# Attention operands repacked so that hi and lo halves fill the full 128-row and 128-column PE array: V layout, K residual duplication, QK and AV products

A Trainium2 kernel in Tile, reviewed for correctness before it was run.

## The reference

~~~python
import jax, jax.numpy as jnp
from jax import lax
import numpy as np
D_MODEL = 1024
BATCH = 1
SEQ = 512
DEPTH = 1
CHUNK = 64
Q_BLOCK = 128
HEAD_DIM = 64
N_ATTN_HEADS = 8
D_ATTN = N_ATTN_HEADS * HEAD_DIM
N_IDX_HEADS = 8
IDX_DIM = 64
TOPK_MAX = 256
D_CONV = D_MODEL - D_ATTN
N_CONV_GROUPS = 8
CONV_WIDTH = 3
D_FF = 2816
D_PLE = 256
LN_EPS = 1e-5
DN_ALPHA = (2 * DEPTH) ** 0.25
DN_BETA = (8 * DEPTH) ** -0.25
IDX_SCALE = (N_IDX_HEADS ** -0.5) * (IDX_DIM ** -0.5)
SPLIT_SIZES = (D_ATTN, D_ATTN, D_ATTN, N_IDX_HEADS * IDX_DIM, IDX_DIM, N_IDX_HEADS, D_CONV, D_CONV, D_CONV)
D_IN = sum(SPLIT_SIZES)
kernel_name = "hybrid_dsa_shortconv_macaron_deepnorm"
def alibi_slopes():
    h = jnp.arange(1, N_ATTN_HEADS + 1, dtype=jnp.float32)
    return jnp.exp2(-8.0 * h / N_ATTN_HEADS)
def layer_norm(x, g, b):
    xf = x.astype(jnp.float32)
    mu = jnp.mean(xf, axis=-1, keepdims=True)
    xc = xf - mu
    var = jnp.mean(xc * xc, axis=-1, keepdims=True)
    y = xc * lax.rsqrt(var + LN_EPS) * g.astype(jnp.float32) + b.astype(jnp.float32)
    return y.astype(x.dtype)
def swiglu(x, wg, wu, wd):
    return (jax.nn.silu(x @ wg) * (x @ wu)) @ wd
def short_conv_mixer(bg, cg, u, conv_w):
    s = u.shape[1]
    z = cg * u
    zp = jnp.pad(z, ((0, 0), (CONV_WIDTH - 1, 0), (0, 0)))
    y = sum(conv_w[j] * zp[:, j:j + s] for j in range(CONV_WIDTH))
    return bg * y
def dsa_attention(q, k, v, q_idx, k_idx, w_idx):
    b, s = q.shape[0], q.shape[1]
    topk = min(TOPK_MAX, s // 4)
    nb = s // Q_BLOCK
    slopes = alibi_slopes()
    key_pos = jnp.arange(s)
    k_idx_f = k_idx.astype(jnp.float32)
    def block(args):
        qb, qib, wb, start = args
        q_pos = start + jnp.arange(Q_BLOCK)
        limit = (q_pos // CHUNK + 1) * CHUNK
        rel = jnp.einsum('bqhd,bsd->bqhs', qib.astype(jnp.float32), k_idx_f)
        score = jnp.einsum('bqhs,bqh->bqs', jax.nn.relu(rel), wb.astype(jnp.float32))
        admissible = key_pos[None, :] < limit[:, None]
        score = jnp.where(admissible[None], score, -jnp.inf)
        _, idx = lax.top_k(score, topk)
        valid = idx < limit[None, :, None]
        kg = jax.vmap(lambda kb, ib: kb[ib])(k, idx)
        vg = jax.vmap(lambda vb, ib: vb[ib])(v, idx)
        logits = jnp.einsum('bqhd,bqkhd->bhqk', qb, kg).astype(jnp.float32) * (HEAD_DIM ** -0.5)
        dist = jnp.abs(q_pos[None, :, None] - idx).astype(jnp.float32)
        logits = logits - slopes[None, :, None, None] * dist[:, None]
        logits = jnp.where(valid[:, None], logits, -jnp.inf)
        probs = jax.nn.softmax(logits, axis=-1).astype(v.dtype)
        return jnp.einsum('bhqk,bqkhd->bqhd', probs, vg)
    def to_blocks(a):
        return a.reshape(b, nb, Q_BLOCK, *a.shape[2:]).swapaxes(0, 1)
    starts = jnp.arange(nb) * Q_BLOCK
    out = lax.map(block, (to_blocks(q), to_blocks(q_idx), to_blocks(w_idx), starts))
    return out.swapaxes(0, 1).reshape(b, s, N_ATTN_HEADS * HEAD_DIM)
def setup_inputs(seed: int = 0) -> dict:
    key = jax.random.key(seed)
    ks = jax.random.split(key, 24)
    f32 = jnp.float32
    def nrm(k, shape, scale):
        return jax.random.normal(k, shape, f32) * scale
    x = nrm(ks[0], (BATCH, SEQ, D_MODEL), 1.0)
    p = nrm(ks[1], (DEPTH, BATCH, SEQ, D_PLE), 1.0)
    w_in = nrm(ks[2], (DEPTH, D_MODEL, D_IN), D_MODEL ** -0.5)
    w_in = w_in.at[:, :, 2 * D_ATTN:3 * D_ATTN].multiply(DN_BETA)
    return {
        "x": x,
        "p": p,
        "ln1_g": 1.0 + nrm(ks[3], (DEPTH, D_MODEL), 0.02),
        "ln1_b": nrm(ks[4], (DEPTH, D_MODEL), 0.02),
        "ffn1_wg": nrm(ks[5], (DEPTH, D_MODEL, D_FF), D_MODEL ** -0.5),
        "ffn1_wu": nrm(ks[6], (DEPTH, D_MODEL, D_FF), DN_BETA * D_MODEL ** -0.5),
        "ffn1_wd": nrm(ks[7], (DEPTH, D_FF, D_MODEL), DN_BETA * D_FF ** -0.5),
        "w_in": w_in,
        "conv_w": nrm(ks[8], (DEPTH, CONV_WIDTH, D_CONV), CONV_WIDTH ** -0.5),
        "w_out": nrm(ks[9], (DEPTH, D_MODEL, D_MODEL), DN_BETA * D_MODEL ** -0.5),
        "ln2_g": 1.0 + nrm(ks[10], (DEPTH, D_MODEL), 0.02),
        "ln2_b": nrm(ks[11], (DEPTH, D_MODEL), 0.02),
        "ffn2_wg": nrm(ks[12], (DEPTH, D_MODEL, D_FF), D_MODEL ** -0.5),
        "ffn2_wu": nrm(ks[13], (DEPTH, D_MODEL, D_FF), DN_BETA * D_MODEL ** -0.5),
        "ffn2_wd": nrm(ks[14], (DEPTH, D_FF, D_MODEL), DN_BETA * D_FF ** -0.5),
        "ln3_g": 1.0 + nrm(ks[15], (DEPTH, D_MODEL), 0.02),
        "ln3_b": nrm(ks[16], (DEPTH, D_MODEL), 0.02),
        "ple_gate_w": nrm(ks[17], (DEPTH, D_MODEL, D_MODEL), D_MODEL ** -0.5),
        "ple_proj_w": nrm(ks[18], (DEPTH, D_PLE, D_MODEL), D_PLE ** -0.5),
    }
def reference(x, p, ln1_g, ln1_b, ffn1_wg, ffn1_wu, ffn1_wd, w_in, conv_w, w_out,
              ln2_g, ln2_b, ffn2_wg, ffn2_wu, ffn2_wd, ln3_g, ln3_b, ple_gate_w, ple_proj_w):
    b, s, _ = x.shape
    split_points = list(np.cumsum(SPLIT_SIZES)[:-1])
    for i in range(DEPTH):
        x = layer_norm(DN_ALPHA * x + 0.5 * swiglu(x, ffn1_wg[i], ffn1_wu[i], ffn1_wd[i]), ln1_g[i], ln1_b[i])
        h = x @ w_in[i]
        q, k, v, qi, ki, wi, bg, cg, u = jnp.split(h, split_points, axis=-1)
        attn = dsa_attention(
            q.reshape(b, s, N_ATTN_HEADS, HEAD_DIM),
            k.reshape(b, s, N_ATTN_HEADS, HEAD_DIM),
            v.reshape(b, s, N_ATTN_HEADS, HEAD_DIM),
            qi.reshape(b, s, N_IDX_HEADS, IDX_DIM),
            ki,
            wi * IDX_SCALE,
        )
        conv = short_conv_mixer(bg, cg, u, conv_w[i])
        mix = jnp.concatenate([attn, conv], axis=-1) @ w_out[i]
        x = layer_norm(DN_ALPHA * x + mix, ln2_g[i], ln2_b[i])
        x = layer_norm(DN_ALPHA * x + 0.5 * swiglu(x, ffn2_wg[i], ffn2_wu[i], ffn2_wd[i]), ln3_g[i], ln3_b[i])
        x = x + jax.nn.sigmoid(x @ ple_gate_w[i]) * (p[i] @ ple_proj_w[i])
    return x
_drawn_inputs = setup_inputs
def setup_inputs(seed=0):
    import zlib
    import numpy as np
    out = dict(_drawn_inputs(seed))
    spreads = {}
    factors = {'ln2_g': 9.08, 'ln2_b': 8.765, 'ln3_g': 9.19, 'ln3_b': 9.186}
    for name, (base, spread) in spreads.items():
        noise = np.random.default_rng([zlib.crc32(name.encode()), seed]).standard_normal(out[name].shape)
        drawn = base * np.exp(spread * noise) if base else spread * noise
        out[name] = __import__('jax').numpy.asarray(drawn.astype(out[name].dtype))
    for name, factor in factors.items():
        out[name] = (out[name] * factor).astype(out[name].dtype)
    return out
~~~

## The kernel before

This version passed the check below.

~~~python
from contextlib import ExitStack
import concourse.bass as bass
import concourse.tile as tile
from concourse import mybir
from concourse._compat import with_exitstack
F32 = mybir.dt.float32
F32R = mybir.dt.float32r
AF = mybir.ActivationFunctionType
ALU = mybir.AluOpType
P = 128
S = 512
D = 1024
F = 2816
NTB = S // P
NDC = D // P
NH = 8
HD = 64
TOPK = min(256, S // 4)
LN_EPS = 1e-5
ALPHA = 2.0 ** 0.25
IDX_SCALE = (8 ** -0.5) * (64 ** -0.5)
C_Q, C_K, C_V, C_QI, C_KI, C_WI, C_BG, C_CG, C_U = 0, 512, 1024, 1536, 2048, 2112, 2120, 2632, 3144
BIG = 1.0e30
NEG = -1.0e38
REPL = -3.0e38
NPAGES = 38
WSTEPS = (1, 2, 1)
BANKS = ((0, 1), (4, 5), (6,), (7, 2, 3))
AHEAD = 25
AHEAD_N = 150
AHEAD2 = 400
AHEAD_D1 = 125
AHEAD_D2 = 0
NEMB = 2
AHEAD_P = 150
NV = 1
NQK = 3
NCH = 20
NPRE = 1
AHEAD_V = 100
AHEAD_I = 100
AHEAD_C = 50
AHEAD_Q = 50
AHEAD_O = 0
AHEAD_O2 = 75
OB = ("fill", "all", "all", "all")
AHEAD_G = 200
NWARM = 3
AHEAD_F1 = 100
AHEAD_F2 = 50
GROUPS1 = (4, 4, 4, 4, 6)
GROUPS2 = (4, 4, 4, 4, 6)
NPLAIN1 = 2
NPLAIN2 = 2
PASSES = ((0, 0), (0, 1), (1, 0))
TOFF = (0, 128, 384, 768, 1280)
@with_exitstack
def layer_kernel(ctx: ExitStack, tc: tile.TileContext, x, ln1_g, ln1_b, ffn1_wg, ffn1_wu, ffn1_wd, w_in,
                 conv_w, w_out, ln2_g, ln2_b, ffn2_wg, ffn2_wu, ffn2_wd, ln3_g, ln3_b, ple_gate_w, ple_proj_w, x_t, p_t, out):
    nc = tc.nc
    sb = ctx.enter_context(tc.tile_pool(name="sb", bufs=1))
    pp = ctx.enter_context(tc.tile_pool(name="pp", bufs=1, space=bass.MemoryType.PSUM))
    x, out = x[0], out[0]
    w_in, w_out = w_in[0], w_out[0]
    counts = {}
    def count(kind):
        counts[kind] = counts.get(kind, 0) + 1
        return counts[kind] - 1
    def ring(kind, n, shape, dt=F32):
        i = count(kind)
        return sb.tile(shape, dt, tag=f"{kind}{i % n}", name=f"{kind}_{i}")
    free_pages = list(range(NPAGES))
    owner = {}
    def page(shape, dt=F32R):
        i = free_pages.pop(0)
        t = sb.tile(shape, dt, tag=f"pg{i}", name=f"pg{i}_{count('pg')}")
        owner[id(t)] = (i, t)
        return t
    def free(*tiles):
        for t in tiles:
            free_pages.append(owner.pop(id(t))[0])
    GROUPS = {"all": (0, 1, 2, 3, 4, 5, 6, 7), "main": (0, 1, 2, 3), "sc": (4, 5, 6, 7),
              "fill": BANKS[0], "qk": BANKS[1], "av": BANKS[2], "pt": BANKS[3]}
    def bank(group):
        g = GROUPS[group]
        return pp.tile([P, 512], F32, tag=f"bk{g[count('bank' + group) % len(g)]}", name=f"bk_{count('bank')}")
    ident = sb.tile([P, P], F32, name="ident")
    nc.gpsimd.memset(ident, 0.0)
    nc.gpsimd.affine_select(out=ident, in_=ident, compare_op=ALU.not_equal, fill=1.0, base=0,
                            pattern=[[-1, P]], channel_multiplier=1)
    mhalf = sb.tile([P, 1], F32, name="mhalf")
    nc.gpsimd.memset(mhalf, -0.5)
    def split(hi, lo, src):
        nc.scalar.copy(hi, src)
        nc.vector.tensor_sub(lo, src, hi.bitcast(F32))
    def unit(src, shape, ahead=AHEAD):
        with tc.high_priority(offset=ahead):
            r = page(shape, F32)
            nc.sync.dma_start(r, src)
            hi, lo = page(shape), page(shape)
            split(hi, lo, r)
            free(r)
        return hi, lo
    def rows(w, r0, n):
        return w[r0:r0 + n * P].rearrange("(c p) n -> p c n", p=P)
    def mm(ps, pairs, first=True, last=True):
        n = len(pairs)
        for i, (st, mv) in enumerate(pairs):
            for k, (a, b) in enumerate(PASSES):
                nc.tensor.matmul(ps, lhsT=st[a], rhs=mv[b], start=first and i == 0 and k == 0,
                                 stop=last and i == n - 1 and k == 2)
    nat = [sb.tile([P, D], F32, tag=f"nat{t}", name=f"nat{t}") for t in range(NTB)]
    def new_xT():
        i = count("xT")
        return [sb.tile([P, NDC, S], F32R, tag=f"xT{k}", name=f"xT{k}_{i}") for k in range(2)]
    def transpose_tb(xT, t, group):
        for h in range(2):
            ps = bank(group)
            for c in range(4):
                nc.tensor.transpose(ps[:, c * P:(c + 1) * P], nat[t][:, (4 * h + c) * P:(4 * h + c + 1) * P], ident)
            dst = [xT[k][:, 4 * h:4 * h + 4, t * P:(t + 1) * P] for k in range(2)]
            split(dst[0], dst[1], ps.rearrange("p (c n) -> p c n", n=P))
    def bcast(src):
        t = page([P, D], F32)
        with tc.high_priority(offset=AHEAD):
            nc.sync.dma_start(t, bass.AP(tensor=src.tensor, offset=src.offset, ap=[[0, P], [1, D]]))
        return t
    def ln_tb(r, stats, g, b):
        mv = ring("mv", 4, [P, 4])
        nc.vector.bn_aggr(mv[:, 0:2], stats.rearrange("p a b -> p (a b)"))
        nc.vector.tensor_scalar(mv[:, 2:3], mv[:, 1:2], LN_EPS / ALPHA ** 2, None, op0=ALU.add)
        nc.gpsimd.tensor_tensor(mv[:, 3:4], mv[:, 2:3], mhalf, op=ALU.pow)
        nc.vector.scalar_tensor_tensor(r, r, mv[:, 0:1], g, op0=ALU.subtract, op1=ALU.mult)
        nc.vector.scalar_tensor_tensor(r, r, mv[:, 3:4], b, op0=ALU.mult, op1=ALU.add)
    def ts(t):
        return slice(t * P, (t + 1) * P)
    def both(tile2, *idx):
        return tuple(tile2[(slice(None), k) + idx] for k in range(2))
    class Quarters:
        def __init__(self):
            i = count("xT")
            self.big = [sb.tile([P, 4, 4, 256], F32R, tag=f"xT{k}", name=f"xq{k}_{i}") for k in range(2)]
            self.q, self.raw, self.pages = {}, {}, []
        def slot(self, name):
            if name in ("B11", "B21", "B22", "T1"):
                i = ("B11", "B21", "B22", "T1").index(name)
                self.q[name] = [self.big[k][:, i] for k in range(2)]
            else:
                self.q[name] = [page([P, 4, 256]) for k in range(2)]
                if name != "B12":
                    self.pages += self.q[name]
            return self.q[name]
        def block(self, t, group):
            n, at = t // 2, slice((t % 2) * P, (t % 2 + 1) * P)
            todo = []
            for h in range(2):
                if t % 2 == 0:
                    self.raw[h, n] = page([P, 4, 256], F32)
                    self.slot(f"B{h + 1}{n + 1}")
                ps = bank(group)
                for c in range(4):
                    nc.tensor.transpose(ps[:, c * P:(c + 1) * P], nat[t][:, (4 * h + c) * P:(4 * h + c + 1) * P], ident)
                p3 = ps.rearrange("p (c n) -> p c n", n=P)
                q = self.q[f"B{h + 1}{n + 1}"]
                nc.scalar.copy(q[0][:, :, at], p3)
                todo.append((self.raw[h, n][:, :, at], p3, nc.vector.tensor_sub(q[1][:, :, at], p3, q[0][:, :, at].bitcast(F32))))
            return todo
        def load(self, src, h, n):
            self.raw[h, n] = page([P, 4, 256], F32)
            nc.sync.dma_start(self.raw[h, n], rows(src[:, n * 256:(n + 1) * 256], h * 512, 4))
        def split(self, h, n):
            split(*self.slot(f"B{h + 1}{n + 1}"), self.raw[h, n])
        def copies(self, todo):
            for r, p3, lo in todo:
                cp = nc.scalar.copy(r, p3)
                tc.add_manual_dep(getattr(cp, "ins", cp), getattr(lo, "ins", lo).name,
                                  mybir.DependencyInfo(mybir.DependencyClass.Sync, mybir.DependencyReason.DATA), reason="bank")
        def sums(self):
            B11, B12, B21, B22 = (self.raw[i] for i in ((0, 0), (0, 1), (1, 0), (1, 1)))
            f = [page([P, 4, 256], F32) for _ in range(2)]
            nc.vector.tensor_sub(f[0], B12, B11)
            split(*self.slot("T1"), f[0])
            nc.vector.tensor_sub(f[1], B22, f[0])
            split(*self.slot("T2"), f[1])
            nc.vector.tensor_sub(f[0], B22, B12)
            split(*self.slot("T3"), f[0])
            nc.vector.tensor_sub(f[0], B21, f[1])
            split(*self.slot("T4"), f[0])
            free(*f, *self.raw.values())
        def done(self):
            free(*self.pages)
    def ffn(X, wg, wu, wd, ln_g, ln_b, first, load_nat, groups, nplain, ahead, ahead_f, ahead_d):
        wg, wu, wd = wg[0], wu[0], wd[0]
        CY = 0.5 / ALPHA
        stats = [ring("st", 4, [P, 2, 6]) for _ in range(NTB)]
        mats = (("g", wg), ("u", wu))
        def put(hf):
            ht = page([P, 2, 512])
            split(ht[:, 0], ht[:, 1], hf)
            return ht
        def plain(fc, ws, cuts, ah):
            for nm, w in mats:
                if nm not in ws:
                    ws[nm] = unit(rows(w[:, fc * P:(fc + 1) * P], 0, NDC), [P, NDC, P], ah)
            ps = {nm: bank("all") for nm, _ in mats}
            for n in range(2):
                for nm, _ in mats:
                    mm(ps[nm][:, n * 256:(n + 1) * 256],
                       [((ws[nm][0][:, c], ws[nm][1][:, c]), tuple(z[:, c % 4] for z in X.q[f"B{c // 4 + 1}{n + 1}"])) for c in range(NDC)])
            for u in ws.values():
                free(*u)
            hf = ring("hf", 2, [P, 512])
            s_t = ring("a", 2, [P, 512])
            nc.scalar.activation(s_t, ps["g"], AF.Silu)
            nc.vector.tensor_mul(hf, s_t, ps["u"])
            return put(hf)
        def weights(w, fc, ops, pages):
            r = []
            for c in (0, 4):
                r.append(page([P, 4, 2 * P], F32))
                nc.sync.dma_start(r[-1], rows(w[:, fc * P:(fc + 2) * P], c * P, 4))
            A11, A21, A12, A22 = (r[k][:, :, m * P:(m + 1) * P] for k in range(2) for m in range(2))
            a11 = page([P, 2, 4, P])
            split(a11[:, 0], a11[:, 1], A11)
            ops["A11"] = a11[:, 0], a11[:, 1]
            yield
            a2 = page([P, 4, 2 * P]), page([P, 4, 2 * P])
            split(*a2, r[1])
            ops["A12"], ops["A22"] = (tuple(z[:, :, m * P:(m + 1) * P] for z in a2) for m in range(2))
            yield
            s12, s34 = page([P, 2, 4, P], F32), page([P, 2, 4, P], F32)
            S1, S2, S3, S4 = s12[:, 0], s12[:, 1], s34[:, 0], s34[:, 1]
            nc.vector.tensor_add(S1, A21, A22)
            nc.vector.tensor_sub(S2, S1, A11)
            h12 = page([P, 2, 4, P]), page([P, 2, 4, P])
            split(*h12, s12)
            ops["S1"], ops["S2"] = (tuple(z[:, i] for z in h12) for i in range(2))
            yield
            nc.vector.tensor_sub(S3, A11, A21)
            nc.vector.tensor_sub(S4, A12, S2)
            free(*r, s12)
            h34 = page([P, 2, 4, P]), page([P, 2, 4, P])
            split(*h34, s34)
            free(s34)
            ops["S3"], ops["S4"] = (tuple(z[:, i] for z in h34) for i in range(2))
            pages += [a11, *a2, *h12, *h34]
            yield
        def two(fc, ah):
            W, pages = {nm: {} for nm, _ in mats}, []
            steps = [weights(w, fc, W[nm], pages) for nm, w in mats]
            with tc.high_priority(offset=ah):
                for n in WSTEPS:
                    for g in steps:
                        for _ in range(n):
                            next(g)
            def prod(a, b):
                ps = bank("all").rearrange("p (m n) -> p m n", m=2)
                for i, (nm, _) in enumerate(mats):
                    mm(ps[:, i], [((W[nm][a][0][:, c], W[nm][a][1][:, c]), (X.q[b][0][:, c], X.q[b][1][:, c])) for c in range(4)])
                return ps
            e = [page([P, 2, 2, 256], F32) for _ in range(2)]
            k = [page([P, 2, 2, 256], F32) for _ in range(2)]
            p1, u2, u3, u4 = k[0][:, 0], k[0][:, 1], k[1][:, 0], k[1][:, 1]
            h = []
            def put_chunk(m):
                hf = ring("hf", 2, [P, 512])
                h3 = hf.rearrange("p (a b) -> p a b", a=2)
                s_t = ring("a", 2, [P, 2, 256])
                nc.scalar.activation(s_t, e[m][:, :, 0], AF.Silu)
                nc.vector.tensor_mul(h3, s_t, e[m][:, :, 1])
                h.append(put(hf))
            nc.scalar.copy(p1, prod("A11", "B11"))
            nc.vector.tensor_add(e[0][:, 0], prod("A12", "B21"), p1)
            nc.vector.tensor_add(u2, prod("S2", "T2"), p1)
            p5 = prod("S1", "T1")
            nc.vector.tensor_add(u4, p5, u2)
            nc.vector.tensor_add(e[0][:, 1], prod("S4", "B22"), u4)
            put_chunk(0)
            nc.vector.tensor_add(u3, prod("S3", "T3"), u2)
            nc.vector.tensor_add(e[1][:, 1], p5, u3)
            nc.vector.tensor_add(e[1][:, 0], prod("A22", "T4"), u3)
            put_chunk(1)
            free(*pages, *e, *k)
            return h
        f0 = 0
        for gi, per in enumerate(groups):
            last = gi == len(groups) - 1
            h = []
            while len(h) < per:
                fc = f0 + len(h)
                if fc < nplain:
                    h.append(plain(fc, first if fc == 0 else {}, 2, ahead))
                    if len(h) == nplain:
                        free(*X.q["B12"])
                        X.sums()
                else:
                    h += two(fc, ahead if fc < 4 else ahead_f)
            wds, held = {}, {}
            def wd_rows(i, half):
                if (i, half) not in wds:
                    n2 = min(2, per - i)
                    u = unit(rows(wd[:, half * 512:(half + 1) * 512], (f0 + i) * P, n2), [P, n2, 512], ahead_d)
                    for k in range(n2):
                        wds[i + k, half] = (u[0][:, k], u[1][:, k])
                        held[i + k, half] = u if k == n2 - 1 else ()
                return wds[i, half]
            if gi == 0 and load_nat:
                load_nat()
            if last:
                X.done()
                g_t, b_t = bcast(ln_g[0]), bcast(ln_b[0])
                yT = new_xT()
                for t in range(NTB):
                    for half in range(2):
                        acc = bank("all")
                        for i in range(per):
                            mm(acc, [(both(h[i], ts(t)), wd_rows(i, half))], first=i == 0, last=i == per - 1)
                            if t == NTB - 1:
                                free(*held[i, half])
                        dst = nat[t][:, half * 512:(half + 1) * 512]
                        nc.vector.scalar_tensor_tensor(dst, acc, CY, dst, op0=ALU.mult, op1=ALU.add)
                        nc.vector.bn_stats(stats[t][:, half], dst)
                    ln_tb(nat[t], stats[t], g_t, b_t)
                    transpose_tb(yT, t, "all")
            else:
                for half in range(2):
                    acc = [bank("all") for _ in range(NTB)]
                    for i in range(per):
                        wv = wd_rows(i, half)
                        for t in range(NTB):
                            mm(acc[t], [(both(h[i], ts(t)), wv)], first=i == 0, last=i == per - 1)
                        free(*held[i, half])
                    for t in range(NTB):
                        dst = nat[t][:, half * 512:(half + 1) * 512]
                        nc.vector.scalar_tensor_tensor(dst, acc[t], CY, dst, op0=ALU.mult, op1=ALU.add)
            free(*h)
            f0 += per
        free(g_t, b_t)
        return yT
    p_T, wp = [], []
    def embed_prep():
        p_T.extend(unit(rows(p_t, 0, 2), [P, 2, S], AHEAD_P))
        yield
        for k in range(2):
            wp.append(unit(rows(ple_proj_w[0], k * P, 1), [P, 1, 1024], AHEAD_P))
    prj = []
    def embed(t):
        prj.append(page([P, 1024], F32))
        for half in range(2):
            hs = slice(half * 512, (half + 1) * 512)
            ps = bank("fill" if t < NEMB else "all")
            mm(ps, [((p_T[0][:, c, ts(t)], p_T[1][:, c, ts(t)]),
                     (wp[c][0][:, 0, hs], wp[c][1][:, 0, hs])) for c in range(2)])
            nc.scalar.copy(prj[t][:, hs], ps)
            yield
    first = {}
    warm = sb.tile([P, 512], F32, name="warm")
    nc.vector.memset(warm, 0.0)
    with tc.high_priority(offset=10000), tc.manual_schedule():
        X = Quarters()
        raw = {}
        for (nm, w), n in zip((("g", ffn1_wg), ("u", ffn1_wu)), range(2)):
            X.load(x_t, n, 0)
            raw[nm] = page([P, NDC, P], F32)
            nc.sync.dma_start(raw[nm], rows(w[0][:, :P], 0, NDC))
        for h in range(2):
            X.load(x_t, h, 1)
        ps = bank("all")
        for i in range(NWARM):
            nc.tensor.matmul(ps, lhsT=warm[:, :P], rhs=warm, start=True, stop=True)
        for n, nm in enumerate(("g", "u")):
            X.split(n, 0)
            first[nm] = page([P, NDC, P]), page([P, NDC, P])
            split(*first[nm], raw[nm])
            free(raw[nm])
        for h in range(2):
            X.split(h, 1)
    def load_nat():
        with tc.high_priority(offset=AHEAD_N):
            for t in range(NTB):
                nc.sync.dma_start(nat[t], x[ts(t), :])
    x1T = ffn(X, ffn1_wg, ffn1_wu, ffn1_wd, ln1_g, ln1_b, first, load_nat, GROUPS1, NPLAIN1, AHEAD, AHEAD_F1, AHEAD_D1)
    def colT(u, group, tok0=0, m=P):
        ps = bank(group)
        mm(ps[:m, :S - tok0], [((u[0][:, c], u[1][:, c]), (x1T[0][:, c, tok0:], x1T[1][:, c, tok0:])) for c in range(NDC)])
        free(*u)
        return ps[:, :S - tok0]
    def col_unit(c0, ahead):
        return unit(rows(w_in[:, c0:c0 + P], 0, NDC), [P, NDC, P], ahead)
    v = []
    wv = [unit(rows(w_in[:, C_V:C_V + 512], c * P, 2), [P, 2, 512], AHEAD_V) for c in range(0, NDC, 2)]
    def v_proj(blocks):
        for t in blocks:
            ps = bank("main")
            mm(ps, [((x1T[0][:, c, ts(t)], x1T[1][:, c, ts(t)]), (wv[c // 2][0][:, c % 2], wv[c // 2][1][:, c % 2])) for c in range(NDC)])
            v.append(page([P, 2, 512]))
            split(v[t][:, 0], v[t][:, 1], ps)
            if t == NTB - 1:
                for u in wv:
                    free(*u)
            yield
    for _ in v_proj(range(NV)):
        pass
    HALF = (slice(0, 64), slice(64, 128))
    def stack(dst, ps, scale=None):
        for e in range(2):
            here, there = HALF[e], HALF[1 - e]
            if scale is None:
                nc.scalar.copy(dst[here, e], ps[here])
                nc.vector.tensor_sub(dst[there, e], ps[here], dst[here, e].bitcast(F32))
            else:
                nc.scalar.activation(dst[here, e], ps[here], AF.Copy, scale=scale[here])
                nc.vector.scalar_tensor_tensor(dst[there, e], ps[here], scale[here], dst[here, e].bitcast(F32),
                                               op0=ALU.mult, op1=ALU.subtract)
    def mm64(ps, q, e, at, k_hi, k_lo):
        nc.tensor.matmul(ps, lhsT=q[:, e, at], rhs=k_hi, start=True, stop=False)
        nc.tensor.matmul(ps, lhsT=q[HALF[e], e, at], rhs=k_lo[HALF[e]], start=False, stop=True)
    u = unit(rows(w_in[:, C_KI:C_KI + 72], 0, NDC), [P, NDC, 72], AHEAD_I)
    ps = colT(u, "main", m=72)
    ki = page([P, 2, 512])
    wiT = ring("hf", 2, [P, 512])
    nc.scalar.mul(wiT[64:72], ps[64:72], IDX_SCALE)
    split(ki[0:64, 0], ki[0:64, 1], ps[0:64])
    nc.scalar.copy(ki[64:128], ki[0:64].bitcast(F32))
    wi = sb.tile([P, NTB, 8], F32, name="wi")
    pw = bank("main")
    for t in range(1, NTB):
        nc.tensor.transpose(pw[:, t * 8:(t + 1) * 8], wiT[64:72, ts(t)], ident[64:72, 64:72])
    nc.vector.tensor_copy(wi[:, 1:], pw[:, 8:32].rearrange("p (t n) -> p t n", n=8))
    qi = []
    for j in range(4):
        ps = colT(col_unit(C_QI + j * P, AHEAD_I), "main", tok0=P)
        t_ = page([P, 2, 384])
        stack(t_, ps)
        qi.append(t_)
    dm = sb.tile([P, 1280], F32, name="dm")
    for t in range(NTB):
        w_ = (t + 1) * P
        d = dm[:, TOFF[t]:TOFF[t + 1]]
        dn = ring("a", 2, [P, 512])
        nc.gpsimd.iota(d, pattern=[[1, w_]], base=-t * P, channel_multiplier=-1, allow_small_or_imprecise_dtypes=True)
        nc.gpsimd.tensor_scalar(dn[:, :w_], d, -1.0, None, op0=ALU.mult)
        nc.vector.tensor_tensor(d, d, dn[:, :w_], op=ALU.min)
    nc.vector.memset(dm[0:64, 64:128], -BIG)
    sc = {}
    for t in range(1, NTB):
        w_ = (t + 1) * P
        sc[t] = page([P, 512], F32)
        for h in (0, 2, 4, 6, 1, 3, 5, 7):
            ps = bank("sc")
            mm64(ps[:, :w_], qi[h // 2], h % 2, ts(t - 1), ki[:, 0, :w_], ki[:, 1, :w_])
            rl = ring("a", 2, [P, 512])
            nc.scalar.activation(rl[:, :w_], ps[:, :w_], AF.Relu)
            if h == 0:
                nc.vector.tensor_scalar(sc[t][:, :w_], rl[:, :w_], wi[:, t, h:h + 1], None, op0=ALU.mult)
            else:
                nc.vector.scalar_tensor_tensor(sc[t][:, :w_], rl[:, :w_], wi[:, t, h:h + 1], sc[t][:, :w_], op0=ALU.mult, op1=ALU.add)
        nc.vector.memset(sc[t][0:64, w_ - 64:w_], NEG)
    free(ki, *qi)
    def choose():
        m8 = {t: ring("m8", 3, [P, 8]) for t in sc}
        for k in range(TOPK // 8):
            for t in sc:
                w_ = (t + 1) * P
                nc.vector.max(m8[t], sc[t][:, :w_])
            for t in sc:
                w_ = (t + 1) * P
                nc.vector.match_replace(sc[t][:, :w_], m8[t], sc[t][:, :w_], REPL)
            yield
        for t in sc:
            w_ = (t + 1) * P
            d = dm[:, TOFF[t]:TOFF[t + 1]]
            nc.vector.tensor_scalar(sc[t][:, :w_], sc[t][:, :w_], REPL, -BIG, op0=ALU.not_equal, op1=ALU.mult)
            nc.vector.tensor_add(d, d, sc[t][:, :w_])
        free(*sc.values())
    cw = sb.tile([P, 4, 3], F32, name="cw")
    for j in range(4):
        nc.sync.dma_start(cw[:, j], conv_w[0][:, j * P:(j + 1) * P].rearrange("k p -> p k"))
    convT = []
    def conv():
        for j in range(4):
            ps = colT(col_unit(C_CG + j * P, AHEAD_C), "main")
            z = page([P, 514], F32)
            nc.vector.memset(z[:, 0:2], 0.0)
            nc.scalar.copy(z[:, 2:], ps)
            yield
            ps = colT(col_unit(C_U + j * P, AHEAD_C), "main")
            nc.vector.tensor_mul(z[:, 2:], z[:, 2:], ps)
            y = ring("hf", 2, [P, 512])
            nc.scalar.activation(y, z[:, 0:512], AF.Copy, scale=cw[:, j, 0:1])
            for k in (1, 2):
                nc.vector.scalar_tensor_tensor(y, z[:, k:k + 512], cw[:, j, k:k + 1], y, op0=ALU.mult, op1=ALU.add)
            free(z)
            yield
            ps = colT(col_unit(C_BG + j * P, AHEAD_C), "main")
            nc.vector.tensor_mul(y, y, ps)
            t_ = page([P, 2, 512])
            split(t_[:, 0], t_[:, 1], y)
            convT.append(t_)
            yield
    qs_ = sb.tile([P, 4], F32, name="qs")
    for j in range(4):
        for e in range(2):
            nc.gpsimd.memset(qs_[e * 64:(e + 1) * 64, j:j + 1], HD ** -0.5 * 2.0 ** (2 * j + e + 1))
    qT, kT, kL = {}, {}, {}
    def qk_proj(j, group):
        ps = colT(col_unit(C_Q + j * P, AHEAD_Q), group)
        qT[j] = page([P, 2, 512])
        stack(qT[j], ps, qs_[:, j:j + 1])
        yield
        ps = colT(col_unit(C_K + j * P, AHEAD_Q), group)
        kT[j] = page([P, 2, 512])
        if j % 2 == 0:
            kL[j // 2] = page([P, 2, 512])
        for e in range(2):
            here, there = HALF[e], HALF[1 - e]
            split(kT[j][here, e], kL[j // 2][here, j % 2], ps[here])
            nc.scalar.copy(kT[j][there, e], kT[j][here, e].bitcast(F32))
        yield
    CM = 1.0 / ALPHA
    def out_conv():
        for half in range(2):
            hs = slice(half * 512, (half + 1) * 512)
            wo = [unit(rows(w_out[:, hs], 512 + c * P, 2), [P, 2, 512], AHEAD_O) for c in (0, 2)]
            for t in range(NTB):
                ps = bank("fill")
                mm(ps, [(both(convT[c], ts(t)), (wo[c // 2][0][:, c % 2], wo[c // 2][1][:, c % 2])) for c in range(4)])
                dst = nat[t][:, hs]
                nc.vector.scalar_tensor_tensor(dst, ps, CM, dst, op0=ALU.mult, op1=ALU.add)
                yield
            for u in wo:
                free(*u)
        free(*convT)
    def chain(*gens):
        for g in gens:
            yield from g
    def pull(g, n=1):
        for _ in range(n):
            next(g, None)
    ch = choose()
    fill = chain(v_proj(range(NV, NTB)), conv(), *[qk_proj(j, "main") for j in range(NQK)])
    done = 0
    for i in range(NTB - NV + 12 + 2 * NQK):
        while done < min(TOPK // 8 + 1, (i + 1) * (TOPK // 8 + 1) / NCH):
            pull(ch)
            done += 1
        pull(fill)
    pull(ch, 100)
    pull(fill, 100)
    attnT = []
    soft = {}
    def softmax(h):
        j, e = h // 2, h % 2
        slope = 2.0 ** -(h + 1)
        a = soft[h] = ring("a", 2, [P, 1280])
        st = ring("ss", 2, [P, NTB, 3])
        for t in range(NTB):
            w_ = (t + 1) * P
            o = slice(TOFF[t], TOFF[t + 1])
            ps = bank("qk")
            mm64(ps[:, :w_], qT[j], e, ts(t), kT[j][:, e, :w_], kL[j // 2][:, j % 2, :w_])
            nc.vector.tensor_tensor_reduce(a[:, o], ps[:, :w_], dm[:, o], -slope, 3.0e38, ALU.add, ALU.min, st[:, t, 0:1])
            nc.scalar.activation(a[:, o], a[:, o], AF.Exp, bias=st[:, t, 0:1], scale=-1.0, accum_out=st[:, t, 1:2])
            nc.vector.reciprocal(st[:, t, 2:3], st[:, t, 1:2])
            nc.vector.tensor_scalar(a[:, o], a[:, o], st[:, t, 2:3], None, op0=ALU.mult)
    def av(h, fill):
        j, e = h // 2, h % 2
        a = soft[h]
        pT = {}
        pages = []
        for blocks in ((0,), (1, 3), (2,)):
            ps = bank("pt")
            n, at = 0, {}
            for b in blocks:
                at[b] = n
                for t in range(b, NTB):
                    nc.tensor.transpose(ps[:, n:n + P], a[:, TOFF[t] + b * P:TOFF[t] + (b + 1) * P], ident)
                    n += P
            pg = page([P, 2, n])
            split(pg[:, 0], pg[:, 1], ps[:, :n])
            pages.append(pg)
            for b in blocks:
                pT[b] = both(pg, slice(at[b], at[b] + (NTB - b) * P))
        pull(fill)
        po = bank("av")
        for b in range(NTB):
            mm(po[:, b * P:], [(both(v[b], slice(j * P, (j + 1) * P)), pT[b])], first=b == 0, last=b == NTB - 1)
        free(*pages)
        if e == 0:
            attnT.append(page([P, 2, 512]))
        pr = slice(e * 64, (e + 1) * 64)
        split(attnT[j][pr, 0], attnT[j][pr, 1], po[pr])
    fill = chain(*[qk_proj(j, "fill") for j in range(NQK, 4)], out_conv(), embed_prep(), *[embed(t) for t in range(NEMB)])
    softmax(0)
    softmax(1)
    pull(fill, NPRE)
    for h in range(NH):
        if 0 < h and h + 1 < NH:
            softmax(h + 1)
        pull(fill)
        av(h, fill)
        if h % 2:
            free(qT[h // 2], kT[h // 2])
        if h % 4 == 3:
            free(kL[h // 4])
    pull(fill, 100)
    free(*v)
    g_t, b_t = bcast(ln2_g[0]), bcast(ln2_b[0])
    wo = [unit(rows(w_out, c * P, 1), [P, 1, 1024], AHEAD_O2) for c in range(4)]
    X = Quarters()
    for t in range(NTB):
        stats = ring("st", 4, [P, 2, 6])
        for half in range(2):
            hs = slice(half * 512, (half + 1) * 512)
            ps = bank(OB[t])
            mm(ps, [(both(attnT[c], ts(t)), (wo[c][0][:, 0, hs], wo[c][1][:, 0, hs])) for c in range(4)])
            dst = nat[t][:, hs]
            nc.vector.scalar_tensor_tensor(dst, ps, CM, dst, op0=ALU.mult, op1=ALU.add)
            nc.vector.bn_stats(stats[:, half], dst)
        ln_tb(nat[t], stats, g_t, b_t)
        X.copies(X.block(t, "all"))
    for u in wo:
        free(*u)
    free(g_t, b_t, *attnT)
    pull(chain(*[embed(t) for t in range(NEMB, NTB)]), 100)
    for u in wp:
        free(*u)
    free(*p_T)
    x3T = ffn(X, ffn2_wg, ffn2_wu, ffn2_wd, ln3_g, ln3_b, {}, None, GROUPS2, NPLAIN2, AHEAD2, AHEAD_F2, AHEAD_D2)
    wgs = [unit(rows(ple_gate_w[0], c * P, 1), [P, 1, 1024], AHEAD_G) for c in range(NDC)]
    for t in range(NTB):
        for half in range(2):
            cuts = (0, 512) if (t, half) != (NTB - 1, 1) else (0, 256, 512)
            for c0, c1 in zip(cuts, cuts[1:]):
                hs = slice(half * 512 + c0, half * 512 + c1)
                n = c1 - c0
                ps = bank("all")
                mm(ps[:, :n], [((x3T[0][:, c, ts(t)], x3T[1][:, c, ts(t)]), (wgs[c][0][:, 0, hs], wgs[c][1][:, 0, hs])) for c in range(NDC)])
                sg = ring("a", 2, [P, 512])
                nc.scalar.activation(sg[:, :n], ps[:, :n], AF.Sigmoid)
                nc.vector.tensor_mul(sg[:, :n], sg[:, :n], prj[t][:, hs])
                ot = ring("hf", 2, [P, 512])
                nc.vector.tensor_add(ot[:, :n], sg[:, :n], nat[t][:, hs])
                nc.sync.dma_start(out[ts(t), hs], ot[:, :n])
_INS = ["x", "ln1_g", "ln1_b", "ffn1_wg", "ffn1_wu", "ffn1_wd", "w_in", "conv_w", "w_out", "ln2_g", "ln2_b",
        "ffn2_wg", "ffn2_wu", "ffn2_wd", "ln3_g", "ln3_b", "ple_gate_w", "ple_proj_w", "x_t", "p_t"]
def kernel(**inputs):
    import numpy as _np
    import concourse.bacc as _bacc
    import concourse.tile as _tile
    from concourse import mybir as _mybir
    from concourse.bass_utils import run_bass_kernel_spmd as _run
    nc = _bacc.Bacc("TRN2", target_bir_lowering=False, num_devices=1, dynamic_dma_scratch_size=1024)
    arrays, args = {}, []
    inputs = dict(inputs, x_t=inputs["x"][0].T, p_t=inputs["p"][0, 0].T)
    for name in _INS:
        a = _np.ascontiguousarray(inputs[name])
        arrays[f"in_{name}_dram"] = a
        args.append(nc.dram_tensor(f"in_{name}_dram", a.shape, _mybir.dt.from_np(a.dtype), kind="ExternalInput").ap())
    args.append(nc.dram_tensor("out_0_dram", (1, S, D), _mybir.dt.float32, kind="ExternalOutput").ap())
    with _tile.TileContext(nc) as tc:
        layer_kernel(tc, *args)
    r = _run(nc, [arrays], core_ids=[0])
    return r.results[0]["out_0_dram"]
~~~

## The change

The change makes the attention and index-score matmuls use the whole PE array. In `mm64` the residual of K now sits on both partition halves, so the second matmul contracts all 128 rows and also adds the lo·lo term. V is stored per head as 64 hi columns followed by 64 lo columns. One stationary operand then produces both partial products in the two halves of a PSUM bank, which cuts AV from three matmuls per block to two; the halves are added on evacuation.

~~~diff
--- before.py
+++ after.py
@@ -392,10 +392,10 @@
     def v_proj(blocks):
         for t in blocks:
             ps = bank("main")
             mm(ps, [((x1T[0][:, c, ts(t)], x1T[1][:, c, ts(t)]), (wv[c // 2][0][:, c % 2], wv[c // 2][1][:, c % 2])) for c in range(NDC)])
-            v.append(page([P, 2, 512]))
-            split(v[t][:, 0], v[t][:, 1], ps)
+            v.append(page([P, NH, 2, HD]))
+            split(v[t][:, :, 0], v[t][:, :, 1], ps.rearrange("p (h d) -> p h d", h=NH))
             if t == NTB - 1:
                 for u in wv:
                     free(*u)
             yield
@@ -413,9 +413,9 @@
                 nc.vector.scalar_tensor_tensor(dst[there, e], ps[here], scale[here], dst[here, e].bitcast(F32),
                                                op0=ALU.mult, op1=ALU.subtract)
     def mm64(ps, q, e, at, k_hi, k_lo):
         nc.tensor.matmul(ps, lhsT=q[:, e, at], rhs=k_hi, start=True, stop=False)
-        nc.tensor.matmul(ps, lhsT=q[HALF[e], e, at], rhs=k_lo[HALF[e]], start=False, stop=True)
+        nc.tensor.matmul(ps, lhsT=q[:, e, at], rhs=k_lo, start=False, stop=True)
     u = unit(rows(w_in[:, C_KI:C_KI + 72], 0, NDC), [P, NDC, 72], AHEAD_I)
     ps = colT(u, "main", m=72)
     ki = page([P, 2, 512])
     wiT = ring("hf", 2, [P, 512])
@@ -508,15 +508,14 @@
         qT[j] = page([P, 2, 512])
         stack(qT[j], ps, qs_[:, j:j + 1])
         yield
         ps = colT(col_unit(C_K + j * P, AHEAD_Q), group)
-        kT[j] = page([P, 2, 512])
-        if j % 2 == 0:
-            kL[j // 2] = page([P, 2, 512])
+        kT[j], kL[j] = page([P, 2, 512]), page([P, 2, 512])
         for e in range(2):
             here, there = HALF[e], HALF[1 - e]
-            split(kT[j][here, e], kL[j // 2][here, j % 2], ps[here])
-            nc.scalar.copy(kT[j][there, e], kT[j][here, e].bitcast(F32))
+            split(kT[j][here, e], kL[j][here, e], ps[here])
+            for z in (kT[j], kL[j]):
+                nc.scalar.copy(z[there, e], z[here, e].bitcast(F32))
         yield
     CM = 1.0 / ALPHA
     def out_conv():
         for half in range(2):
@@ -557,9 +556,9 @@
         for t in range(NTB):
             w_ = (t + 1) * P
             o = slice(TOFF[t], TOFF[t + 1])
             ps = bank("qk")
-            mm64(ps[:, :w_], qT[j], e, ts(t), kT[j][:, e, :w_], kL[j // 2][:, j % 2, :w_])
+            mm64(ps[:, :w_], qT[j], e, ts(t), kT[j][:, e, :w_], kL[j][:, e, :w_])
             nc.vector.tensor_tensor_reduce(a[:, o], ps[:, :w_], dm[:, o], -slope, 3.0e38, ALU.add, ALU.min, st[:, t, 0:1])
             nc.scalar.activation(a[:, o], a[:, o], AF.Exp, bias=st[:, t, 0:1], scale=-1.0, accum_out=st[:, t, 1:2])
             nc.vector.reciprocal(st[:, t, 2:3], st[:, t, 1:2])
             nc.vector.tensor_scalar(a[:, o], a[:, o], st[:, t, 2:3], None, op0=ALU.mult)
@@ -583,14 +582,19 @@
                 pT[b] = both(pg, slice(at[b], at[b] + (NTB - b) * P))
         pull(fill)
         po = bank("av")
         for b in range(NTB):
-            mm(po[:, b * P:], [(both(v[b], slice(j * P, (j + 1) * P)), pT[b])], first=b == 0, last=b == NTB - 1)
+            vb = v[b][:, h].rearrange("p k d -> p (k d)")
+            for k in range(2):
+                nc.tensor.matmul(po[:, b * P:], lhsT=vb, rhs=pT[b][k], start=b == 0 and k == 0, stop=b == NTB - 1 and k == 1)
         free(*pages)
         if e == 0:
             attnT.append(page([P, 2, 512]))
-        pr = slice(e * 64, (e + 1) * 64)
-        split(attnT[j][pr, 0], attnT[j][pr, 1], po[pr])
+        pr = HALF[e]
+        low, o = ring("hf", 2, [P, 512]), ring("hf", 2, [P, 512])
+        nc.scalar.copy(low[HALF[0]], po[HALF[1]])
+        nc.vector.tensor_add(o[pr], po[HALF[0]], low[HALF[0]])
+        split(attnT[j][pr, 0], attnT[j][pr, 1], o[pr])
     fill = chain(*[qk_proj(j, "fill") for j in range(NQK, 4)], out_conv(), embed_prep(), *[embed(t) for t in range(NEMB)])
     softmax(0)
     softmax(1)
     pull(fill, NPRE)
@@ -599,11 +603,9 @@
             softmax(h + 1)
         pull(fill)
         av(h, fill)
         if h % 2:
-            free(qT[h // 2], kT[h // 2])
-        if h % 4 == 3:
-            free(kL[h // 4])
+            free(qT[h // 2], kT[h // 2], kL[h // 2])
     pull(fill, 100)
     free(*v)
     g_t, b_t = bcast(ln2_g[0]), bcast(ln2_b[0])
     wo = [unit(rows(w_out, c * P, 1), [P, 1, 1024], AHEAD_O2) for c in range(4)]
~~~

## The check

The check is the build for the chip, then a run in the instruction-level simulator with its race detector on. The run must end, and the outputs must be finite and agree with the reference within bounds. The ways it can end:

A. it passes
B. a data race: two accesses to the same memory (SBUF, PSUM or DRAM) that nothing orders, a PSUM bank conflict among them
C. a semaphore race: a wait that different increments can meet, or an increment or clear that is not ordered with a wait and can change what the wait sees
D. deadlock or hang: instructions wait on each other for ever, whether the build finds the cycle, the simulator stops, or the run times out
E. NaN or inf turns up in an output or on the way
F. wrong values: finite, but they differ from the reference by more than the check allows
G. a read of memory that was never written or still holds another tile's data, or an access out of bounds
H. the build refuses the kernel: no space, an operand or instruction that the hardware rules do not allow, or a check of the builder such as low-precision accumulation
I. the chip stops the program with an error

## The review, before the run

**AV product and PSUM bank 6 (least trust).** `v[b][:, h]` is `[P, 2, 64]`, merged to 128 contiguous columns. Output rows 0–63 are therefore v_hi·p and rows 64–127 are v_lo·p, and `rhs=pT[b][k]` for k = 0, 1 adds p_hi and p_lo.
- `start` is set only at b=0, k=0. There `po[:, 0:]` covers all 512 columns on all four quadrants, so the written-bits are cleared and set once. The seven later matmuls accumulate on columns `b*P:`. By the Trainium skill's PSUM page, a second start in that bank would wipe the sums; there is none.
- `pT[b]` is (4−b)·128 wide, which matches `po[:, b*P:]`.

**Evacuation.**
- `nc.scalar.copy(low[HALF[0]], po[HALF[1]])` moves partitions 64–127 to 0–63. ScalarE already makes such shifts in `kT[j][there, e]`, in both directions.
- `tensor_add(o[pr], po[HALF[0]], low[HALF[0]])` has one PSUM and one SBUF input, both starting at partition 0, with a possibly shifted output. `stack` already uses this shape.
- The add needs `low`, so the two readers of bank 6 are ordered. The next `po` waits for both.
- The following `split` reads `o[pr]` and `attnT[j][pr, 0]` at the same start partition, so the VectorE rule about differing quadrants is met.
- `low` is read only on rows 0–63, which are written. `o` is read only on `pr`, also written.

**Ring `hf`.** Each `av` takes two entries, so `low` and `o` get different tags, and the next head reuses each tag after its last access in program order. `conv`, which holds `y` across a `yield`, is drained by `pull(fill, 100)` before attention. `out_conv` and `embed` do not use `hf`. There is no cycle over slots.

**V layout.** `[P, NH, 2, HD]` is 1024 words, the same as `[P, 2, 512]`. `ps.rearrange("p (h d) -> p h d", h=NH)` gives `[P, 8, 64]`, equal to `v[t][:, :, 0]`. Strided hi views with `bitcast(F32)` are already used by `Quarters.block`. The old column `j*128 + e*64 + d` equals h*64 + d, so heads keep their order and `attnT` rows are unchanged. No other code reads `v`.

**`mm64`.** `q[here, e]` is hi and `q[there, e]` is lo, so `k_lo` must be present on both halves.
- For the index keys, `nc.scalar.copy(ki[64:128], ki[0:64].bitcast(F32))` copies both slots 0 and 1.
- For K, the loop `for z in (kT[j], kL[j])` duplicates both tiles for both e, so all 128 rows of `kL[j][:, e, :w_]` are written.
- The result is q_hi·k_hi + q_lo·k_hi + q_hi·k_lo + q_lo·k_lo, at least as accurate as before. All writers still write F32R tiles.

**Page count (38).** `kL` grows from one page per two pairs to one per pair.
- Entering attention: 4 `v`, 4 `convT`, 9 for j = 0..2, making 17.
- `qk_proj(3)` brings 20, the three `pg` pages 23, and the first `out_conv` units 27, with 28 while a raw page is live.
- With `attnT[0]` and the pages of head 1 it reaches 28 again, then falls by three at each odd head.
- During `choose`, at most about 20 are live. The list never empties.

**Frees.** `free(qT[h // 2], kT[h // 2], kL[h // 2])` runs after odd h. `softmax(h + 1)` at that point uses the next pair, and `softmax` for the freed pair has already been emitted. Pair 3 is projected by h = 0 and first used by `softmax(6)` at h = 5. Every access to a page precedes its next owner in program order, so slot waits only point backwards.

**Numerics.** Top-k selection is sensitive to tiny score changes, and the lo·lo term shifts scores at about 2^-24 relative. A near-tie flip is the remaining worry, but the move is towards the exact product.

**SBUF and PSUM size.** There are no new tags and no tag grows.

Chances: A 91%, B 1%, C 0.5%, D 1%, E 0.5%, F 3%, G 1%, H 1.5%, I 0.5%.

Forecast: A.

## The result

The version passed the check. It also gave the right result on a Trainium2 chip.

## Which parts matter

Each of these was run through the same check:

- the change without its part at lines 396 to 397 (from `v.append(page([P, 2, 512]))`) of the kernel before: was refused by the build ("ValueError: Input dims and shape must have the same length. input_dims = [["p"], ["k"], ["d"]], input_shape = [128, 512] /   line 664, in kernel: layer_kernel(tc, *args) /   line 605, in layer_kernel: av(h, fill)")
- the change without its part at lines 417 to 417 (from `nc.tensor.matmul(ps, lhsT=q[HALF[e], e, at], rhs=k_lo[HALF[e]], start=`) of the kernel before: passed the check
- the change without its part at lines 587 to 587 (from `mm(po[:, b * P:], [(both(v[b], slice(j * P, (j + 1) * P)), pT[b])], fi`) of the kernel before: was refused by the build ("IndexError: slice (Some(0), Some(128), None) for dimension 2 is out of range [0, 2] for [128, 8, 2, 64] /   line 603, in layer_kernel: av(h, fill) /   line 586, in av: mm(po[:, b * P:], [(both(v[b], slice(j * P, (j + 1) * P)), pT[b])], first=b == 0, last=b == NTB - 1)")

## Why

**AV product in one bank.** `v[b][:, h].rearrange("p k d -> p (k d)")` gives 64 hi columns followed by 64 lo columns. PSUM rows 0–63 therefore collect v_hi and rows 64–127 collect v_lo. Running `rhs=pT[b][k]` for k = 0, 1 adds p_hi and p_lo to both, so all four partial products are formed where `PASSES` formed three.

`start=b == 0 and k == 0` fires once per head, on a matmul that covers all 512 columns and all 128 output rows. The other seven add to it. Written as `start=b == 0`, the flag would fire again at k = 1 and discard v·p_hi for block 0 (not run).

**The layout and its reader belong together.** With the old `v` allocation the build stopped at the new reader: `v[b][:, h]` was `[128, 512]`, one dimension short for "p k d". With the old AV line the build stopped at `slice(j * P, (j + 1) * P)`, which lands on the dimension of size 2. These two refusals show that the two parts depend on each other in shape. That the head order is right follows from j·128 + e·64 + d = h·64 + d and from the passing run.

**Evacuation.** The halves are added through `low`, because a VectorE instruction may take only one tensor from PSUM. The Trainium skill's "PSUM — Partial Sum Buffer" says that a second one is read as zeros, without an error. `tensor_add(o[pr], po[HALF[0]], low[HALF[0]])` has one PSUM input. By that page, adding the two halves of `po` directly would have dropped the half given second on the chip (not run).

The add needs `low`, so the ScalarE read of the bank comes before the VectorE read. The next head's first matmul into the same bank is ordered after both by the framework.

`split` now takes both inputs of its subtraction from SBUF: `o[pr]` and the hi part of `attnT[j][pr, 0]`. Both start at the first row of `pr`. Leaving `o` on rows 0–63 for odd heads would have set quadrant 0 against quadrant 2 (not run).

**The K residual.** `q[:, e]` holds hi on its own half and lo on the other. A full 128-row contraction needs k_lo on both halves. `for z in (kT[j], kL[j])` writes the missing half of each tile, for both e. For the index keys, `nc.scalar.copy(ki[64:128], ki[0:64].bitcast(F32))` already copied both slots.

Had `kL[j]` been left out of that loop, the matmul would have read unwritten rows (not run).

The run with the old second matmul of `mm64` passed. That form contracts only `HALF[e]`, so the lo·lo term is not needed for this check, and the rest of the change stands without it.

**Slots.** Each `av` takes two `hf` tiles, so `low` and `o` always get different tags, and each tag is reused only after its last reader in code order. One `kL` page per pair raises the count during the attention heads to a peak of 28 of 38, at the first `out_conv` units and again in head 1. `free(qT[h // 2], kT[h // 2], kL[h // 2])` comes after the pair's last `softmax` has been emitted.

**Not settled.** No run leaves out the `kL` duplication, the evacuation or the frees on their own, so for these the account rests on reading and on the passing run. The margin of the comparison is not shown. No timing is shown, so nothing here tells whether the fuller array made the kernel faster.

## On a chip

This version also gave the right result on a Trainium2 chip, so the outcome of that run is known. In general a simulator pass need not show the hang that the Trainium skill's "VectorE: DVE Perf Modes" describes for a VectorE instruction whose two SBUF inputs start in different quadrants, together with a later VectorE instruction that does not wait for it; the code keeps this `split` out of that case by placing `o` on `pr`, and the framework makes such later instructions wait. Whether the simulator models that hang is not shown.

## The review in hindsight

The forecast was right. The deciding step was the trace of the AV bank: one start over all 512 columns and four quadrants, seven accumulating matmuls, then an evacuation with one PSUM and one SBUF input, with `low` ordering the two readers. The check that k_lo is written on both halves closed the next risk, and the page count with real numbers closed the slot question.

One step has weak support. The review says that the lo·lo term "shifts scores at about 2^-24 relative". Nothing shown gives the width of float32r, so that figure cannot be derived. The firmer argument is in the review's `mm64` part: the new sum contains the old three products plus the missing fourth. The run with the old `mm64` line later showed that the check passes without the extra term in the score and logit products.

## What to carry to other kernels

When hi and lo halves are packed into one stationary operand, check the layout and every reader of it together; here either one alone was refused by the build. Check that a matmul widened to all 128 rows finds every row of both operands written. When partial sums end up in two halves of a PSUM bank, add them with at most one PSUM input per VectorE instruction, and give two SBUF inputs the same start quadrant. Count the start flags per accumulation group: here one, on the group's first matmul, which covers everything the later ones add to. Check also that no other group still open in the same bank and quadrants sets its own.
